# A change to a kernel

A Trainium2 kernel in Tile. Each change is traced through the code before it is run; then its result is given, and at the end why.

## The inputs

From the reference program:

~~~python
D_MODEL = 1024
BATCH = 1
SEQ = 512
DEPTH = 2
GRID_W = 64
CTX_LEN = 256
HEAD_DIM = 64
MIX_GROUP_WIDTH = D_MODEL // 2
ROPE_THETA = 10000.0
BLOCK_Q = 128
NORM_EPS = 1e-6
NEG_INF = -1e30
MLP_HIDDEN = 4 * D_MODEL
A_HEADS = MIX_GROUP_WIDTH // HEAD_DIM
A_KV_HEADS = A_HEADS // 4
B_HEADS = MIX_GROUP_WIDTH // HEAD_DIM
B_WIDTH = B_HEADS * HEAD_DIM
B_DECAY_LORA = 64
B_AAA_LORA = 64
B_GATE_LORA = 128
B_GN_EPS = 64e-5
B_IN = 3 * B_WIDTH + 2 * B_DECAY_LORA + 2 * B_AAA_LORA + B_GATE_LORA
C_HEADS = MIX_GROUP_WIDTH // HEAD_DIM
C_KV_HEADS = C_HEADS // 4
WINDOW = 128
D_HEAD_DIM = 64
D_HEADS = MIX_GROUP_WIDTH // D_HEAD_DIM
D_INNER = D_HEADS * D_HEAD_DIM
D_GROUPS = 2
D_STATE = 128
D_CONV = 5
D_XBC = D_INNER + 2 * D_GROUPS * D_STATE
CHUNK = 128
N_EVEN = (DEPTH + 1) // 2
N_ODD = DEPTH // 2
AB_SIZES = (A_HEADS * HEAD_DIM, A_KV_HEADS * HEAD_DIM, A_KV_HEADS * HEAD_DIM, B_IN)
AB_IN = sum(AB_SIZES)
CD_IN = sum(CD_SIZES)
F32 = jnp.float32
~~~

The reference program's inputs, by name, type and shape:

~~~text
x: float32 [1, 512, 1024]
c: float32 [1, 1024]
ctx: float32 [1, 256, 1024]
c_ctx: float32 [1024]
w_mod: float32 [2, 1024, 6144]
b_mod: float32 [2, 6144]
norm_mix: float32 [2, 1024]
norm_mlp: float32 [2, 1024]
w_out: float32 [2, 1024, 1024]
mlp_w1: float32 [2, 1024, 4096]
mlp_w2: float32 [2, 4096, 1024]
final_norm: float32 [1024]
ab_w_in: float32 [1, 1024, 2688]
a_q_norm: float32 [1, 64]
a_k_norm: float32 [1, 64]
b_mu_prev: float32 [1, 1920]
b_mu_next: float32 [1, 1920]
b_w0: float32 [1, 2, 512]
b_w2: float32 [1, 2, 64, 512]
b_a0: float32 [1, 2, 512]
b_a2: float32 [1, 2, 64, 512]
b_g2: float32 [1, 128, 512]
b_k_k: float32 [1, 512]
b_k_a: float32 [1, 512]
b_r_k: float32 [1, 8, 64]
b_ln_w: float32 [1, 512]
b_ln_b: float32 [1, 512]
cd_w_in: float32 [1, 1024, 2320]
c_sink: float32 [1, 8]
d_conv_w: float32 [1, 5, 1024]
d_conv_b: float32 [1, 1024]
d_dt_bias: float32 [1, 2, 8]
d_A_log: float32 [1, 2, 8]
d_D: float32 [1, 8]
d_norm_w: float32 [1, 512]
~~~

## The kernel

This version passes the check below. Parts that the changes do not touch are left out, as marked.

~~~python
import math
from contextlib import ExitStack
import numpy as np
import concourse.bass as bass
import concourse.tile as tile
from concourse import mybir
from concourse._compat import with_exitstack
F32 = mybir.dt.float32
F32R = mybir.dt.float32r
AF = mybir.ActivationFunctionType
ALU = mybir.AluOpType
AX = mybir.AxisListType
PSUM = bass.MemoryType.PSUM
DRAM = bass.MemoryType.DRAM
P = 128
D = 1024
KT = 8
NCTX = 256
NLAT = 512
NT = NCTX + NLAT
NTT = NT // P
MLPG = 8
EPS = 1e-6
GN_EPS = 64e-5
DECAY = math.exp(-0.5)
C = 32
NCH = NT // C
NB = NT // 64
WINDOW = 128
CTX_SEG = (0, NCTX, 1)
LAT_SEG = (NCTX, NLAT, 0)
HALVES = (slice(0, 64), slice(64, 128))
TILES = ((0, 1, 2, 3, 4, 5), (1, 0, 5, 4, 3, 2))
BLOCKS = (tuple(range(NB)), (3, 2, 1, 0, 11, 10, 9, 8, 7, 6, 5, 4))
F1_ORDER = ["B0", "B1", "C0", "C1", "x0", "x1", "x2", "x3", "k", "v", "q0", "q1", "q2", "q3"]
CONV_INDEX = {n: i for i, n in enumerate(["x0", "x1", "x2", "x3", "B0", "B1", "C0", "C1"])}
F_ORDER = ["wd", "ad", "gd"] + [f"{n}{p}" for p in range(4) for n in "krv"]
F_INDEX = {n: i for i, n in enumerate(
    ["r0", "r1", "r2", "r3", "k0", "k1", "k2", "k3", "v0", "v1", "v2", "v3", "wd", "ad", "gd"])}
class Cols:
    def __init__(self):
        self.at, self.parts, self.n = {}, [], 0
    def add(self, name, a):
        a = np.asarray(a)
        a = a.reshape(P, -1)
        self.at[name] = (self.n, a.shape[1])
        self.parts.append(a)
        self.n += a.shape[1]
    def array(self):
        return np.ascontiguousarray(np.concatenate(self.parts, axis=1))
def feat(a):
    a = np.asarray(a)
    a = a.reshape(a.shape[:-1] + (a.shape[-1] // P, P))
    return np.moveaxis(a, -1, 0).reshape(P, -1)
def constants():
    f = np.float32
    c = Cols()
    p = np.arange(P)
    c.add("ident", np.eye(P, dtype=f))
    c.add("ones", np.ones((P, P), f))
    same = (p[:, None] // 64 == p[None, :] // 64).astype(f)
    c.add("blk", same)
    c.add("blk2", (p[:, None] // 64 == np.arange(2)[None, :]).astype(f))
    d = p % 64
    partner = p + np.where(d % 32 < 16, 16, -16)
    perm = np.zeros((P, P), f)
    perm[partner, p] = 1
    c.add("perm", perm)
    tok = np.arange(NLAT)
    inv = (f(10000.0) ** (-np.arange(16, dtype=f) / f(16))).astype(f)
    pos = np.where((d < 32)[:, None], (tok // 64)[None, :], (tok % 64)[None, :]).astype(f)
    ang = pos * inv[d % 16][:, None]
    c.add("cos", np.cos(ang).astype(f))
    c.add("sin", (np.sin(ang) * np.where(d % 32 < 16, -1, 1)[:, None]).astype(f))
    s = p % 32
    t = np.arange(32)
    head, slot = p // 64, (p // 32) % 2
    own = (head[:, None] == np.arange(2)[None, :])[:, :, None]
    for dr in (0, 1):
        isk = slot == dr
        sgn = np.where(isk, 1.0, -1.0).astype(f)
        if dr == 0:
            inc, exc = t[None, :] >= s[:, None], t[None, :] > s[:, None]
        else:
            inc, exc = t[None, :] <= s[:, None], t[None, :] < s[:, None]
        c.add(f"rmask{dr}", (own * inc[:, None, :] * sgn[:, None, None]).astype(f))
        c.add(f"kmask{dr}", (own * (exc & isk[:, None])[:, None, :]).astype(f))
        c.add(f"sgn{dr}", sgn)
        c.add(f"umask{dr}", (~isk).astype(f)[:, None])
    c.add("abmask", (t[None, :] > s[:, None]).astype(f))
    m, n = p[:, None], p[None, :]
# ... lines 92 to 118 left out
    def rows(a):
        return np.broadcast_to(np.asarray(a).reshape(1, -1), (P, np.asarray(a).size))
# ... lines 121 to 125 left out
QPERM = np.concatenate([np.concatenate([np.arange(64) + 64 * h, np.arange(64) + 64 * (h + 4)]) for h in range(4)])
YPERM = np.arange(512).reshape(2, 2, 2, 64).transpose(0, 2, 1, 3).reshape(-1)
def tiles_k(w):
    k, n = w.shape
    return np.ascontiguousarray(w.reshape(k // P, P, n // P, P).transpose(2, 1, 0, 3).reshape(n // P, P, k))
def pack(i):
# ... lines 132 to 142 left out
    off = {n: 768 + P * F_INDEX[n] for n in F_INDEX}
    cols = [np.arange(off[n], off[n] + P) for n in F_ORDER]
    cols += [512 + np.arange(P), 640 + np.arange(P)]
    cols.append(QPERM)
    o["win0"] = tiles_k(w[:, np.concatenate(cols)])
    w = i["cd_w_in"][0]
    cols = [1792 + np.arange(512), 1280 + np.arange(512), 512 + np.arange(256), QPERM]
    o["win1"] = tiles_k(w[:, np.concatenate(cols)])
    o["winz"] = np.ascontiguousarray(w[:, 768:1280].reshape(2, 4, P, 2, 256).transpose(3, 0, 2, 1, 4).reshape(2, 2, P, 1024))
    o["windt"] = np.ascontiguousarray(w[:, 2304:].reshape(KT, P, 16).transpose(1, 0, 2).reshape(P, KT * 16))
    rows = [np.concatenate([QPERM, 512 + n]) for n in (YPERM, np.arange(512))]
    o["wout"] = np.stack([tiles_k(i["w_out"][l][rows[l]]) for l in range(2)])
    o["w1"] = np.stack([tiles_k(i["mlp_w1"][l]) for l in range(2)])
# ... lines 156 to 158 left out
AMODS = [1,2]
BMODS = []
INVS = 'VGV'
MODS = [1]*30
FILL = '[[],[q_[3]],[q_[2]],[aqk,avv,q_[0],q_[1]]]'
@with_exitstack
def tile_trunk(ctx: ExitStack, tc: tile.TileContext, t: dict, out, cc: Cols, pc: Cols):
    nc = tc.nc
    V, A, G, T = nc.vector, nc.scalar, nc.gpsimd, nc.tensor
    def pool(name, bufs=1, space=bass.MemoryType.SB, stack=ctx, side="left"):
        waits = "pool" if space == DRAM else "tile"
        return stack.enter_context(tc.tile_pool(name=name, bufs=bufs, space=space, side=side, reuse_waits=waits))
    uid = [0]
    def u(s):
        uid[0] += 1
        return f"{s}_{uid[0]}"
    cp = pool("const")
    wp = pool("weights")
    dr = pool("dram", 1, DRAM)
    cst = cp.tile([P, cc.n], F32, name="cst")
    par = cp.tile([P, pc.n], F32, name="par")
    nc.sync.dma_start(par, t["par"])
    nc.scalar.dma_start(cst[:, 0:256], t["const"][:, 0:256])
    def K(name, a=0, n=None):
        s, w = cc.at[name]
        return cst[:, s + a:s + (w if n is None else a + n)]
    def Q(name, a=0, n=None):
        s, w = pc.at[name]
        return par[:, s + a:s + (w if n is None else a + n)]
    ident, ones = K("ident"), K("ones")
    banks = {}
    def psum_pool(stack, side="left", **tags):
        for tag, v in tags.items():
            banks[tag] = v if isinstance(v, str) else (pool(u(f"ps_{tag}"), 1, PSUM, stack, side),) + v + (tag,)
    def psum(tag, name):
        if isinstance(banks[tag], str):
            tag = banks[tag]
        v = banks[tag]
        if isinstance(v, list):
            v.append(v.pop(0))
            v = v[0]
        p, bufs, n, tag = v
        return p.tile([P, 512 * n], F32, tag=tag, name=u(name), bufs=bufs)
    def split(hi, lo, src, lo_eng=None):
        A.activation(out=hi, in_=src, func=AF.Copy)
        (lo_eng or V).tensor_tensor(out=lo, in0=src, in1=hi.bitcast(F32), op=ALU.subtract)
    def weight(src, n=1024, pool=None):
        raw = wp.tile([P, 1024], F32, tag="wraw", name=u("wraw"), bufs=3)[:, 0:n]
        nc.sync.dma_start(raw, src)
        hi = (pool or wp).tile([P, 1024], F32R, tag="whi", name=u("whi"), bufs=3 if pool else 2)[:, 0:n]
        lo = (pool or wp).tile([P, 1024], F32R, tag="wlo", name=u("wlo"), bufs=3 if pool else 2)[:, 0:n]
        split(hi, lo, raw)
        return hi, lo
    SEGS = (CTX_SEG, LAT_SEG)
    def cols2(seg):
        return slice(256 + seg[0], 256 + seg[0] + seg[1])
    class Split:
        def __init__(self, tags, name):
            self.parts = {s[0]: psum(tag, name)[:, 0:s[1]] for tag, s in zip(tags, SEGS)}
        def __call__(self, s):
            return self.parts[s[0]]
    def part(ps, s):
        return ps(s) if isinstance(ps, Split) else ps[:, cols2(s)]
    def tokens(s):
        return slice(s[0], s[0] + s[1])
    def product(items, xh, xl, ks, segs, first=True, last=True, k0=0):
        n = len(ks)
        for sg in segs:
            for j, k in enumerate(ks):
                for ps, (wh, wl), w0 in items:
                    c = slice(w0 + 128 * (k0 + j), w0 + 128 * (k0 + j + 1))
                    for q, (a, b) in enumerate(((wh, xh), (wh, xl), (wl, xh))):
                        for s in sg:
                            T.matmul(part(ps, s), lhsT=a[:, c], rhs=b[:, k, s[0]:s[0] + s[1]],
                                     start=first and j == 0 and q == 0, stop=last and j == n - 1 and q == 2)
    def sigmoid(out, in_, tmp, halfbias=None):
        A.activation(out=tmp, in_=in_, func=AF.Tanh, scale=0.5, **({} if halfbias is None else {"bias": halfbias}))
        V.tensor_scalar(out=out, in0=tmp, scalar1=1.0, scalar2=0.5, op0=ALU.add, op1=ALU.mult)
    mhalf = cp.tile([P, 48], F32, name="mhalf")
    V.memset(mhalf, -0.5)
    def rsqrt(out, in_, scale, eps, n):
        V.tensor_scalar(out=out, in0=in_, scalar1=scale, scalar2=eps, op0=ALU.mult, op1=ALU.add)
        G.tensor_tensor(out=out, in0=out, in1=mhalf[:, 0:n], op=ALU.pow)
    modp = pool("mod")
    modT = modp.tile([P, 2, 48, 2], F32, name="modT")
    cs = modp.tile([P, KT, 32], F32, name="cs")
    V.memset(cs, 0.0)
    csg = modp.tile([P, KT * 2], F32, name="csg")
# ... lines 247 to 249 left out
    def modulation(l, j, small=None, tags=("mod", "s")):
        ps = psum(tags[0], "mod")
        for k in range(KT):
            for n in range(2):
                if small is None:
                    wm = wp.tile([P, 1024], F32, tag="wraw", name=u("wmod"), bufs=3)
                    nc.sync.dma_start(wm, t["wmod"][3 * l + j - 1, k, n])
                for m in range(2):
                    r, c = 64 * n + 32 * m, slice(512 * m, 512 * m + 512)
                    if small is not None:
                        half = small.tile([P, 512], F32, tag="wm", name=u("wmod"), bufs=2)
# ... lines 261 to 264 left out
        if small is None:
            rows = wp.tile([P, 1024], F32, tag="wraw", name=u("mrows"), bufs=3)[:, 0:512]
        else:
            rows = small.tile([P, 512], F32, tag="wm", name=u("mrows"), bufs=2)
# ... lines 269 to 277 left out
    def first_modulation(q, np_):
        ps = psum("mod", "mod")
        for kp in range(KT // 2):
            wm = np_.tile([P, 1024], F32, tag="wm", name=u("wmod"), bufs=6)
# ... lines 282 to 287 left out
        rows = np_.tile([P, P], F32, tag="mrows", name=u("mrows"), bufs=2)
# ... lines 289 to 296 left out
    def steps(*gens):
        for g in gens:
            for _ in g:
                yield
    def advance(gen):
        next(gen, None)
    def norm_scale(l, which, wname, a=None, k=0, n=KT):
        if a is None:
            a = modp.tile([P, KT, 2], F32, name=u("nscale"))
        V.scalar_tensor_tensor(out=a[:, k:k + n], in0=modT[:, l, 8 * which + k:8 * which + k + n, :], scalar=1.0,
                               in1=Q(wname, 8 * l + k, n).unsqueeze(2).to_broadcast([P, n, 2]),
                               op0=ALU.add, op1=ALU.mult)
        return a
    def mod(l, which, k, v):
        return modT[:, l, 8 * which + k, v:v + 1]
    onesr = cp.tile([P, P], F32R, name="onesr")
    V.tensor_copy(out=onesr, in_=ones)
    def add_squares(np_, acc, x, k, s, eng=G):
        ts = slice(s[0], s[0] + s[1])
        if k == 0:
            A.activation(out=acc[:, ts], in_=x[:, k, ts], func=AF.Square)
            return
        sq = np_.tile([P, NT], F32, tag="nsq", name=u("nsq"), bufs=2)
        A.activation(out=sq[:, ts], in_=x[:, k, ts], func=AF.Square)
        (V if k == KT - 1 else eng).tensor_tensor(out=acc[:, ts], in0=acc[:, ts], in1=sq[:, ts], op=ALU.add)
    def rms_rows(np_, acc, s, tag):
# ... lines 323 to 326 left out
        r = np_.tile([P, 4], F32, tag="nr", name=u("nr"))[:, 0:n]
        rsqrt(r, pr[:, 0:2 * n:2], 1.0 / D, EPS, n)
        rr = [np_.tile([P, 4], F32R, tag=f"nr{j}", name=u("nrs"))[:, 0:n] for j in (0, 1)]
        split(rr[0], rr[1], r)
        dg = np_.tile([P, 2, 4, P], F32R, tag="ndiag", name=u("ndiag"))
# ... lines 332 to 338 left out
    def norm_tile(np_, x, bc, a, l, shift, hh, hl, s, k, eng):
        ts = slice(s[0], s[0] + s[1])
        y = np_.tile([P, NT], F32, tag="ny", name=u("ny"), bufs=2)[:, ts]
        V.scalar_tensor_tensor(out=y, in0=x[:, k, ts], scalar=a[:, k, s[2]:s[2] + 1], in1=bc, op0=ALU.mult, op1=ALU.mult)
        A.activation(out=hh[:, k, ts], in_=y, func=AF.Identity, bias=mod(l, shift, k, s[2]))
        if eng is V:
            V.scalar_tensor_tensor(out=hl[:, k, ts], in0=y, scalar=mod(l, shift, k, s[2]),
                                   in1=hh[:, k, ts].bitcast(F32), op0=ALU.add, op1=ALU.subtract)
        else:
            G.tensor_scalar(out=y, in0=y, scalar1=mod(l, shift, k, s[2]), scalar2=None, op0=ALU.add)
            G.tensor_tensor(out=hl[:, k, ts], in0=y, in1=hh[:, k, ts].bitcast(F32), op=ALU.subtract)
    def norm_mod(np_, x, acc, a, l, shift, hh, hl, s, tag):
        bc = rms_rows(np_, acc, s, tag)
        for k in range(KT):
            norm_tile(np_, x, bc, a, l, shift, hh, hl, s, k, G if s[2] else V)
    s0 = ctx.enter_context(ExitStack())
    qD = dr.tile([5, P, NT], F32, name="qD")
    vaD = dr.tile([P, NTT, P], F32, name="vaD")
    arD = [dr.tile([NTT, P, 4, 256], F32, name=f"arD{d}") for d in (0, 1)]
    kbD = [dr.tile([NTT, P, 4, 256], F32, name=f"kbD{d}") for d in (0, 1)]
    vD = dr.tile([NT, 2, 4, 64], F32, name="vD")
    g1D = dr.tile([4, P, NT], F32, name="g1D")
    g2D = dr.tile([4, P, NT], F32, name="g2D")
    oD = dr.tile([KT, P, NT], F32, name="oD")
    ttD = dr.tile([3, P, 1024], F32, name="ttD")
    rwp = pool("rwkv", stack=s0)
    DD = [rwp.tile([P, 4, NCH], F32, name=f"DD{d}") for d in (0, 1)]
    sq8 = rwp.tile([P, NTT, 8], F32, name="sq8")
    with ExitStack() as sa:
        psum_pool(sa, w=(3, 1), l=(3, 1), s=(1, 1), mod=(1, 1))
        hp_ = pool("h", stack=sa, side="right")
        hh = hp_.tile([P, KT, NT], F32R, name="hh")
        hl = hp_.tile([P, KT, NT], F32R, name="hl")
        muc = rwp.tile([P, 15], F32, name="muc")
        V.tensor_tensor(out=muc, in0=Q("mup"), in1=Q("mun"), op=ALU.add)
        V.tensor_scalar(out=muc, in0=muc, scalar1=-1.0, scalar2=1.0, op0=ALU.mult, op1=ALU.add)
        with ExitStack() as sx:
            xp = pool("x0", stack=sx)
            x0 = xp.tile([P, KT, NT], F32, name="x0")
            with tc.high_priority():
                for k in range(KT):
                    (nc.sync if k % 2 else nc.scalar).dma_start(x0[:, k, :], t["x"][:, k * NT:(k + 1) * NT])
                acc = xp.tile([P, NT], F32, name="acc0")
# ... lines 382 to 384 left out
                rb = xp.tile([P, NT], F32, name="rb")
                for s, tag in zip(SEGS, ("s", "l")):
                    A.activation(out=rb[:, s[0]:s[0] + s[1]], in_=rms_rows(xp, acc, s, tag), func=AF.Copy)
            a0 = modp.tile([P, KT, 2], F32, name="nscale")
# ... lines 389 to 405 left out
        lor = aq.tile([P, 1024], F32, tag="lor", name="lor", bufs=1)
        nc.scalar.dma_start(lor, t["lora"][0:2].rearrange("a p n -> p a n"))
        g2w = ap.tile([P, 512], F32, name="g2w")
        nc.scalar.dma_start(g2w, t["lora"][2])
        LORA = {"w2": lor[:, 0:512], "a2": lor[:, 512:1024], "g2": g2w}
        scan = aq.tile([P, 256], F32, tag="scan", name="scan", bufs=1)
        G.memset(scan, 1.0)
        G.memset(scan[:, ::C], 0.0)
        wah = ap.tile([P, 2, 8], F32, name="wah")
        for n, nm in enumerate(("w0", "a0")):
            V.tensor_scalar(out=wah[:, n], in0=Q(nm), scalar1=0.5, scalar2=None, op0=ALU.mult)
        kac = ap.tile([P, 4], F32, name="kac")
        V.tensor_scalar(out=kac, in0=Q("ka"), scalar1=-1.0, scalar2=1.0, op0=ALU.mult, op1=ALU.add)
        def project(*ns):
            items = [(Split("ww", "win"), weight(t["win0"][n]), 0) for n in ns]
            product(items, hh, hl, range(KT), (SEGS,) if len(ns) == 1 else [(s,) for s in SEGS])
            for _ in ns:
                for _ in range(MODS[ns[0]]):
                    advance(mods)
            return items[0][0] if len(ns) == 1 else [i[0] for i in items]
        mods = steps(*(modulation(0, j) for j in AMODS))
        def shifted(n, name, bufs=2, ps=None, copy=False):
# ... lines 428 to 430 left out
            f = ap.tile([P, NT], F32, tag=name, name=u(name), bufs=bufs)
# ... lines 432 to 441 left out
        def tile_of(ps, i):
            s = SEGS[i >= NCTX // P]
            return ps(s)[:, P * i - s[0]:P * i - s[0] + P]
        def token_sums(ps, c, sq):
            for i in range(NTT):
                T.matmul(ps[:, c + 2 * i:c + 2 * i + 2], lhsT=sq[:, P * i:P * i + P], rhs=K("blk2"), start=True, stop=True)
        def token_broadcast(r, name):
            e = temp("tbc").rearrange("p (i h e) -> p i h e", i=NTT, h=2)
            V.tensor_copy(out=e, in_=r.rearrange("p (i h) -> p i h", h=2).unsqueeze(3).to_broadcast([P, NTT, 2, 64]))
            ps = Split("ll", name)
            for i in range(NTT):
                T.matmul(tile_of(ps, i), lhsT=e[:, i, :, :].rearrange("p h e -> p (h e)"), rhs=ident, start=True, stop=True)
            return ps
        def temp(name):
            return aq.tile([P, NT], F32, tag="temp", name=u(name), bufs=3)
# ... lines 457 to 464 left out
        def lora(wname, d, p, src):
            ps = Split("ll", "lora")
            r = slice(64 * d, 64 * d + 64)
            for s in SEGS:
                T.matmul(ps(s), lhsT=LORA[wname][r, P * p:P * p + P], rhs=src[r, s[0]:s[0] + s[1]], start=True, stop=True)
            return ps
        def ch(x):
            return x.rearrange("p (c t) -> p c t", t=C)
        ks, kks, rs_, vs = {}, {}, {}, {}
        def load_k(p):
# ... lines 475 to 479 left out
            kr = aq.tile([P, 12], F32, tag="kr", name=u("kr"), bufs=2)
            rsqrt(kr, kps[:, 0:12], 1.0, 1e-12, 12)
            kk = ap.tile([P, NT], F32, tag="kk", name=u("kk"), bufs=2)
# ... lines 483 to 487 left out
        def load_r(p):
            rs_[p] = shifted(4 + 3 * p, "fr", 2)
        def load_v(p):
            v = vs[p] = shifted(5 + 3 * p, "fv", 2)
            vt = temp("vt").rearrange("p (i c) -> p i c", c=P)
            pv = Split("ll", "vt")
            for i in range(NTT):
                T.transpose(tile_of(pv, i), v[:, P * i:P * i + P], ident)
            for s in SEGS:
                A.activation(out=vt.rearrange("p i c -> p (i c)")[:, tokens(s)], in_=pv(s), func=AF.Copy)
            for h in (0, 1):
                nc.sync.dma_start(vD[:, h, p, :].rearrange("(i q) e -> q i e", q=P), vt[:, :, 64 * h:64 * h + 64])
        def body(p, d, kd, mats):
            k, kk, r = ks[p], kks[p], rs_[p]
            sg = ap.tile([P, NT], F32, tag="sg", name=u("sg"), bufs=2)
# ... lines 503 to 506 left out
            a = ap.tile([P, NT], F32, tag="aa", name=u("aa"), bufs=2)
# ... lines 508 to 511 left out
            kd_ = ap.tile([P, NT], F32, tag="kd", name=u("kd"), bufs=2)
# ... lines 513 to 518 left out
            e = ap.tile([P, NCH, C + 1], F32, tag="e", name=u("e"), bufs=2)
            ei = ap.tile([P, NCH, C + 1], F32, tag="ei", name=u("ei"), bufs=1)
# ... lines 521 to 525 left out
            ar = ap.tile([P, NCH, 2, C], F32, tag="ar", name=u("ar"), bufs=2)
            kb = ap.tile([P, NCH, 2, C], F32, tag="kb", name=u("kb"), bufs=2)
# ... lines 528 to 541 left out
        def tail(p, kd):
# ... lines 543 to 545 left out
            rkb = ap.tile([P, P], F32, tag="rkb", name=u("rkb"), bufs=1)
# ... lines 547 to 563 left out
        INV = [eval(q) for q in INVS]
        def inverse(g, eng):
            m, tmp = (aq.tile([P, n], F32, tag=tag, name=u(nm), bufs=1)
# ... lines 567 to 581 left out
        def triangles(p, mats):
# ... lines 583 to 594 left out
            while c0 < NCH:
                g, at = divmod(NCH * p + c0, 32)
                n = min(32 - at, (n0 if c0 < n0 else NCH) - c0)
                if at == 0:
                    abm[g] = aq.tile([P, 32, 32], F32, tag="abm", name=u("abm"), bufs=2)
# ... lines 600 to 606 left out
        def attention_qk(n, nm, j):
            ps = project(n)
            dst = aq.tile([P, NT], F32, tag="qf", name=u("qf"), bufs=1)
# ... lines 610 to 615 left out
            rr = aq.tile([P, 12], F32, tag="kr", name=u("rr"), bufs=2)
# ... lines 617 to 631 left out
        def attention_v():
            ps = project(16)
            vraw = temp("vraw")
            for s in SEGS:
                A.activation(out=vraw[:, tokens(s)], in_=ps(s), func=AF.Copy)
            pv = Split("ll", "vtok")
            for i in range(NTT):
                T.transpose(tile_of(pv, i), vraw[:, P * i:P * i + P], ident)
            vt = temp("vtok")
            for s in SEGS:
                A.activation(out=vt[:, tokens(s)], in_=pv(s), func=AF.Copy)
            nc.scalar.dma_start(vaD.rearrange("p i c -> p (i c)"), vt)
        def attention_q(j):
            return lambda: attention_qk(17 + j, "qn", j)
# ... lines 646 to 665 left out
        for _ in mods:
            pass
    with ExitStack() as sb:
        psum_pool(sb, sc=(1, 2), pt=(2, 1), po=(1, 1), ch=(1, 1), zy=(2, 1))
        tp = pool("attention", stack=sb, side="right")
        bq = pool("b2", stack=sb)
        bp = pool("b", stack=sb)
        kh = tp.tile([P, 2, NT], F32R, name="kh")
        kl = tp.tile([P, 2, NT], F32R, name="kl")
        vtok = tp.tile([P, NTT, P], F32, name="vtok")
        nc.sync.dma_start(vtok, vaD)
        for g in (0, 1):
            kraw = wp.tile([P, 1024], F32R, tag="whi", name=u("kraw"), bufs=2)[:, 0:NT].bitcast(F32)
            for o in HALVES:
                nc.sync.dma_start(kraw[o], qD[4][HALVES[g]])
            split(kh[:, g], kl[:, g], kraw)
        kbd = [bq.tile([P, 4, 2, P], F32, name=f"kbd{n}") for n in range(3)]
        ari = [bq.tile([P, 4, 2, P], F32, name=f"ari{n}") for n in range(3)]
        vms = [[bq.tile([P, 2, 4, 64], F32, name=f"vm{d}{n}") for n in range(2)] for d in (0, 1)]
# ... lines 685 to 687 left out
        ard = [bp.tile([P, 4, 2, 2, 64], F32, name=f"ard{n}") for n in range(5)]
        for n in range(3):
            G.memset(kbd[n], 0.0)
            V.tensor_tensor(out=ari[n].rearrange("p a c n -> p (a c) n")[:, :, 64:128], in0=ident[:, 0:64].unsqueeze(1).to_broadcast([P, 8, 64]),
                            in1=ident[:, 64:128].unsqueeze(1).to_broadcast([P, 8, 64]), op=ALU.add)
        for n in range(5):
            G.memset(ard[n], 0.0)
        tt = bp.tile([P, 3, 32, 32], F32, name="tt")
        for g in range(3):
            nc.sync.dma_start(tt[:, g].rearrange("p a b -> p (a b)"), ttD[g])
        dds = bp.tile([P, 2 * NB, 2, 4], F32, name="dds")
        dsel = bp.tile([P, NB, 2, 4, 2], F32, name="dsel")
        G.tensor_copy(out=dds[:, 0:23, 0, :], in_=DD[0][:, :, 0:23].rearrange("p a n -> p n a"))
        G.tensor_copy(out=dds[:, 0:7, 1, :], in_=DD[1][:, :, 6::-1].rearrange("p a n -> p n a"))
        G.tensor_copy(out=dds[:, 7:23, 1, :], in_=DD[1][:, :, 23:7:-1].rearrange("p a n -> p n a"))
        G.memset(dsel, 1.0)
        for d in (0, 1):
            G.tensor_copy(out=dsel[:, 1:NB, d, :, d], in_=dds[:, 1:2 * NB - 1:2, d, :])
            G.tensor_copy(out=dsel[:, :, d, :, 1 - d], in_=dds[:, 0:2 * NB:2, d, :])
        yacc = bp.tile([P, NTT, 2, 4, 64], F32, name="yacc")
        seen = set()
        turn = [0]
        def prepare(b):
            blk = [BLOCKS[d][b] for d in (0, 1)]
            vm = [vms[d][b % 2] for d in (0, 1)]
            ars, zs, xvs = [], [], []
            ld = []
            for d in (0, 1):
                n = turn[0]
                turn[0] += 1
                i, c = blk[d] // 2, P * (blk[d] % 2)
                kb, ar, bd = kbd[n % 3], ari[n % 3], ard[n % 5]
                nc.sync.dma_start(ar[:, :, :, 0:64], arD[d][i][:, :, c:c + P].rearrange("q a (c n) -> q a c n", c=2))
                for h in (0, 1):
                    r = HALVES[h]
                    nc.sync.dma_start(kb[r, :, :, 64 * h:64 * h + 64], kbD[d][i, r, :, c:c + P].rearrange("q a (c n) -> q a c n", c=2))
                    v = vD[64 * blk[d]:64 * blk[d] + 64, h].rearrange("(j q) a e -> q j (a e)", j=2)
                    for j in (0, 1):
                        s = 32 * (2 * h + d)
                        nc.sync.dma_start(vm[d][s:s + 32, j].rearrange("q a e -> q (a e)"), v[:, 1 - j if d else j, :])
                ld.append((kb, ar))
                ars.append(bd)
                zs.append(bp.tile([P, 4, 2, P], F32, tag="z", name=u("z"), bufs=4))
            def run():
                zks = {}
                for d in (0, 1):
                    kb, ar = ld[d]
                    for h in (0, 1):
                        r = HALVES[h]
                        G.tensor_tensor(out=ars[d][r, :, :, :, 32 * h:32 * h + 32].rearrange("p a c s t -> p (a c) s t"),
                                        in0=ar[r, :, :, 0:64].rearrange("p a c (s t) -> p (a c) s t", s=2),
                                        in1=dsel[r, b, d].rearrange("p a c -> p (a c)").unsqueeze(2).unsqueeze(3).to_broadcast([64, 8, 2, 32]),
                                        op=ALU.mult)
                    for m in (0, 1):
                        ps = psum("zy", "z")
                        for a in (0, 1):
                            for c in (0, 1):
                                T.matmul(ps[:, P * (2 * a + c):P * (2 * a + c) + P], lhsT=kb[:, 2 * m + a, c, :], rhs=ar[:, 2 * m + a, c, :],
                                         start=True, stop=True)
                        pv = ps.rearrange("p (n x) -> p n x", x=P)
                        z = zs[d][:, 2 * m:2 * m + 2].rearrange("p a c x -> p (a c) x")
                        zk = bq.tile([P, 4, 64], F32, tag="zk", name=u("zk"), bufs=4)
                        for dst, c0, nm in ((zk, 32, "kmask"), (z[:, :, 0:64], 0, "rmask")):
                            V.tensor_tensor(out=dst.rearrange("p n (h t) -> p n h t", h=2),
                                            in0=pv[:, :, c0:c0 + 32].unsqueeze(2).to_broadcast([P, 4, 2, 32]),
                                            in1=K(f"{nm}{d}").rearrange("p (h t) -> p h t", h=2).unsqueeze(1).to_broadcast([P, 4, 2, 32]), op=ALU.mult)
                        A.activation(out=z[:, :, 64:128], in_=pv[:, :, 64:128], func=AF.Copy, scale=K(f"sgn{d}"))
                        zks[d, m] = zk
                        yield
                for j in (0, 1):
                    px = psum("zy", "xv")
                    for d in (0, 1):
                        c = 1 - j if d else j
                        for a in range(4):
                            T.matmul(px[64 * d:64 * d + 64, 64 * a:64 * a + 64], lhsT=zks[d, a // 2][:, 2 * (a % 2) + c, :], rhs=vm[d][:, j, a, :],
                                     start=True, stop=True, tile_position=(0, 64 * d))
                    xv = bq.tile([P, 256], F32, tag="xv", name=u("xv"), bufs=4)
                    A.activation(out=xv, in_=px[:, 0:256], func=AF.Copy)
                    xvs.append((xv, [v[:, j].rearrange("p a e -> p (a e)") for v in vm]))
                    yield
            return (blk, ars, zs, xvs), run()
        def step(state, n, win, j):
            blk, ars, zs, xvs = win
            cl = (j, 1 - j)
            if state is not None and n < 2 * NB - 1:
                old = bp.tile([P, 2, 4, 64], F32, tag="old", name=u("old"), bufs=1)
                G.tensor_tensor(out=old.rearrange("p d a e -> p (d a) e"), in0=state.rearrange("p d a e -> p (d a) e"),
                                in1=dds[:, n - 1].rearrange("p d a -> p (d a)").unsqueeze(2).to_broadcast([P, 8, 64]), op=ALU.mult)
            idx = [2 * blk[d] + cl[d] for d in (0, 1)]
            xv, vm = xvs[j]
            hd = [(a, d, h) for a in range(4) for d in (0, 1) for h in (0, 1)]
            if state is not None:
                px = psum("ch", "x")
                for d in (0, 1):
                    for a in range(4):
                        T.matmul(px[64 * d:64 * d + 64, 64 * a:64 * a + 64], lhsT=ars[d][:, a, cl[d], 1, :], rhs=state[:, d, a, :],
                                 start=True, stop=True, tile_position=(0, 64 * d))
                xs = bp.tile([P, 256], F32, tag="xs", name=u("xs"), bufs=1)
                V.tensor_tensor(out=xs, in0=px[:, 0:256], in1=xv, op=ALU.add)
# ... lines 787 to 789 left out
            for a, d, h in hd:
                q, w = 2 * d + h, 32 * (2 * h + 1 - d)
                g, k = divmod(NCH * a + idx[d], 32)
                T.matmul(pu[w:w + 32, 64 * a:64 * a + 64], lhsT=tt[32 * q:32 * q + 32, g, :, k], rhs=xs[32 * q:32 * q + 32, 64 * a:64 * a + 64],
                         start=True, stop=True, tile_position=(32 * q, w))
            vu = []
            for d in (0, 1):
                x = bp.tile([P, 4, 64], F32, tag="vu", name=u("vu"), bufs=4)
                V.scalar_tensor_tensor(out=x.rearrange("p a e -> p (a e)"), in0=pu[:, 0:256], scalar=K(f"umask{d}"),
                                       in1=vm[d], op0=ALU.mult, op1=ALU.add)
                vu.append(x)
            if n == 2 * NB - 1:
                return vu, None
            pd = psum("ch", "s")
            for h in (0, 1):
                for d in (0, 1):
                    for a in range(4):
                        r = HALVES[h]
                        T.matmul(pd[r, 256 * d + 64 * a:256 * d + 64 * a + 64], lhsT=zs[d][r, a, cl[d], 64:128], rhs=vu[d][r, a, :],
                                 start=True, stop=True, tile_position=(64 * h, 64 * h))
            new = bp.tile([P, 2, 4, 64], F32, tag="state", name=u("state"), bufs=3)
            flat = new.rearrange("p d a e -> p (d a e)")
            if state is None:
                A.activation(out=flat, in_=pd, func=AF.Copy)
            else:
                V.tensor_tensor(out=flat, in0=pd, in1=old.rearrange("p d a e -> p (d a e)"), op=ALU.add)
            return vu, new
        def outputs(state, win, j, vu):
            blk, ars, zs, _ = win
            py = psum("zy", "y")
            for d in (0, 1):
                c = 1 - j if d else j
                for a in range(4):
                    o = py[64 * d:64 * d + 64, 64 * a:64 * a + 64]
                    if state is not None:
                        T.matmul(o, lhsT=ars[d][:, a, c, 0, :], rhs=state[:, d, a, :], start=True, stop=False, tile_position=(0, 64 * d))
                    T.matmul(o, lhsT=zs[d][:, a, c, 0:64], rhs=vu[d][:, a, :], start=state is None, stop=True, tile_position=(0, 64 * d))
            for d in (0, 1):
                i, c1, c = blk[d] // 2, blk[d] % 2, 1 - j if d else j
                dst = yacc[HALVES[c], i, c1].rearrange("p a e -> p (a e)")
                src = py[HALVES[d], 0:256]
                if (blk[d], c) in seen:
                    V.tensor_tensor(out=dst, in0=src, in1=dst, op=ALU.add)
# ... lines 833 to 835 left out
        def gates(tiles):
            ggs = []
            for i in tiles:
                gg = bp.tile([P, 1024], F32, tag="gg", name=u("gg"), bufs=2).rearrange("p (g a n) -> p g a n", g=2, a=4)
                nc.sync.dma_start(gg[:, 0], g1D[:, :, P * i:P * i + P].rearrange("a q c -> q a c"))
                nc.sync.dma_start(gg[:, 1], g2D[:, :, P * i:P * i + P].rearrange("a q c -> q a c"))
                ggs.append(gg)
            return ggs
        def finish(tiles, ggs):
            n = len(tiles)
            mean = bp.tile([P, 2, 8], F32, tag="mean", name=u("mean"), bufs=1)
            var = bp.tile([P, 2, 8], F32, tag="var", name=u("var"), bufs=1)
            for j, i in enumerate(tiles):
# ... lines 849 to 852 left out
                sq = bp.tile([P, 8, 64], F32, tag="ysq", name=u("ysq"), bufs=1)
# ... lines 854 to 859 left out
            for j, i in enumerate(tiles):
# ... lines 861 to 868 left out
                o = bp.tile([P, 4, P], F32, tag="oy", name=u("oy"), bufs=2)
# ... lines 870 to 876 left out
        def attend(qi, keys):
# ... lines 878 to 880 left out
            qr = wp.tile([P, 1024], F32R, tag="whi", name=u("qr"), bufs=2).bitcast(F32).rearrange("p (g j c) -> p g j c", g=2, j=4)
# ... lines 882 to 884 left out
            qs = wp.tile([P, 1024], F32R, tag="wlo", name=u("qs"), bufs=2).rearrange("p (g j c) -> p g j c", g=2, j=4)
            A.activation(out=qs, in_=qr, func=AF.Copy)
            V.tensor_tensor(out=qs[64:128], in0=qr[64:128], in1=qs[64:128].bitcast(F32), op=ALU.subtract)
            for g in (0, 1):
                r = HALVES[g]
                prob = []
                for j in range(4):
# ... lines 892 to 897 left out
                    st = tp.tile([P, 4], F32, tag="st", name=u("st"), bufs=6)
# ... lines 899 to 901 left out
                    pr = tp.tile([P, NT], F32, tag="prob", name=u("prob"), bufs=5)
# ... lines 903 to 908 left out
                for kt in range(kt0, kt1):
# ... lines 910 to 912 left out
                    pts = tp.tile([P, 512], F32, tag="pts", name=u("pts"), bufs=2)
# ... lines 914 to 919 left out
            o = tp.tile([P, 4, P], F32, tag="oa", name=u("oa"), bufs=1)
# ... lines 921 to 951 left out
        for at, j in BMODS:
            fill.insert(at, modulation(0, j, tags=("po", "pt")))
        attention = steps(*fill)
        for _ in range(40):
            advance(attention)
        state_mixing(attention)
        for _ in attention:
# ... lines 959 to 961 left out
    xl = xlp.tile([P, KT, NLAT], F32, name="xl")
    xc = xlp.tile([P, KT, NCTX], F32, name="xc")
    def hpair(hp):
        return [hp.tile([P, KT, NT], F32R, tag=n, name=u(n)) for n in ("hh", "hl")]
    def dpair(mp, n):
        return [mp.tile([P, 4, NT], F32R, tag=f"d{n % 2}{p}", name=u(f"d{p}")) for p in "hl"]
    class Stream:
        def __getitem__(self, ix):
            p, k, ts = ix
            if ts.start < NCTX:
                assert ts.stop <= NCTX
                return xc[p, k, ts]
            return xl[p, k, slice(ts.start - NCTX, ts.stop - NCTX)]
    x = Stream()
    class Latent:
        def __init__(self, t):
            self.t = t
        def __getitem__(self, ix):
            p, k, ts = ix
            return self.t[p, k, slice(ts.start - NCTX, ts.stop - NCTX)]
    def update(l, which, x, ps, m, segs):
        for s in segs:
            xs = x[:, m, s[0]:s[0] + s[1]]
            V.scalar_tensor_tensor(out=xs, in0=ps[:, cols2(s)], scalar=mod(l, which, m, s[2]), in1=xs, op0=ALU.mult, op1=ALU.add)
    def output_projection(l, x, half, pair, segs, then=None):
        for m in range(KT):
            w = weight(t["wout"][l, m][:, 512 * half:512 * half + 512], 512)
            ps = psum("w", "wout")
            product([(ps, w, 0)], *pair, range(4), (segs,))
            update(l, 2, x, ps, m, segs)
            if then:
                then(m)
    def load_o(mp, pair, half, segs):
        for s in segs:
            ts = slice(s[0], s[0] + s[1])
            for k in range(4):
                o = mp.tile([P, NT], F32, tag="relu", name=u("oload"), bufs=2)[:, 0:s[1]]
                nc.sync.dma_start(o, oD[4 * half + k][:, ts])
                split(pair[0][:, k, ts], pair[1][:, k, ts], o)
    def mlp(mp, md, l, x, segs, hh, hl, parts, square, then, side=iter(())):
        t0, t1 = segs[0][0], segs[-1][0] + segs[-1][1]
        ts = slice(t0, t1)
        for g in range(MLPG):
            dh, dl = dpair(md, g)
            for js in ((0, 1), (2,), (3,)) if g == 0 else ((0,), (1,), (2,), (3,)):
# ... lines 1007 to 1011 left out
                for j, it in zip(js, items):
                    r = mp.tile([P, NT], F32, tag="relu", name=u("relu"), bufs=2)
# ... lines 1014 to 1029 left out
    LATS = ((256, 256, 0), (512, 256, 0))
    hps = ctx.enter_context(ExitStack())
    hp = pool("hpair", stack=hps, side="right")
    with ExitStack() as sc:
# ... lines 1034 to 1040 left out
        acc = mp.tile([P, NT], F32, name="acc")
# ... lines 1042 to 1052 left out
        def to_next(s):
            if not nxt:
                for _ in mods:
                    pass
                nxt.extend((norm_scale(1, 1, "nmix"), *hpair(hp)))
            norm_mod(mp, x, acc, nxt[0], 1, 0, *nxt[1:], s, "s" if s[0] == 0 else "mod")
        mlp(mp, md, 0, x, SEGS, hh, hl, SEGS, lambda m, s: add_squares(mp, acc, x, m, s), to_next, mods)
        hh, hl = nxt[1:]
    LAT = (LAT_SEG,)
# ... lines 1062 to 1065 left out
    with ExitStack() as sh:
        psum_pool(sh, w=(2, 2), l="pt", s="pt")
        sp = pool("l1", stack=sh)
        def temp(name):
            return sp.tile([P, NT], F32, tag="temp", name=u(name), bufs=3)
        def project(segs, *ns):
            items = [(psum("w", "win"), weight(t["win1"][n]), 0) for n in ns]
            product(items, hh, hl, range(KT), (segs,) if len(ns) == 1 else [(s,) for s in segs])
            return [i[0] for i in items]
        cw = sp.tile([P, 48], F32, name="cw")
# ... lines 1076 to 1092 left out
        def to_tokens(src, dst, tag="l"):
            for j, m in ((0, 512), (512, 256)) if tag == "l" else ((0, NT),):
                o = 0 if tag == "l" else 256
                ps = psum(tag, "tok")
                for c in range(0, m, P):
                    T.transpose(ps[:, o + c:o + c + P], src[:, j + c:j + c + P], ident)
                A.activation(out=dst[:, j // P:(j + m) // P], in_=ps[:, o:o + m].rearrange("p (i c) -> p i c", c=P), func=AF.Copy)
        q1 = kp.tile([P, 2, 4, NLAT], F32R, name="q1")
        k1h = kp.tile([P, 2, NT], F32R, name="k1h")
        k1l = kp.tile([P, 2, NT], F32R, name="k1l")
        vt1 = kp.tile([P, NTT, P], F32, name="vt1")
        def rotary1(dst, ps):
            raw = temp("rraw")
            A.activation(out=raw[:, NCTX:NT], in_=ps[:, 512:1024], func=AF.Copy)
            pr = psum("l", "rot")
            T.matmul(pr, lhsT=K("perm"), rhs=raw[:, NCTX:NT], start=True, stop=True)
            rs = temp("rs")[:, 0:NLAT]
            V.tensor_tensor(out=rs, in0=pr, in1=K("sin"), op=ALU.mult)
            V.tensor_tensor(out=dst, in0=raw[:, NCTX:NT], in1=K("cos"), op=ALU.mult)
            G.tensor_tensor(out=dst, in0=dst, in1=rs, op=ALU.add)
        pk, pv = project(SEGS, 8, 9)
# ... lines 1114 to 1131 left out
        dtw = sp.tile([P, KT * 16], F32, name="dtw")
        nc.sync.dma_start(dtw, t["windt"])
        dwh = sp.tile([P, KT * 16], F32R, name="dwh")
        dwl = sp.tile([P, KT * 16], F32R, name="dwl")
        split(dwh, dwl, dtw)
        ps = psum("w", "dt")
# ... lines 1138 to 1148 left out
        def small(name):
            return kp.tile(N6, F32, name=name)
        def rows6(name):
            return Q(name).unsqueeze(1).to_broadcast(N6)
# ... lines 1153 to 1165 left out
        am = sp.tile([P, 16], F32, name="am")
# ... lines 1167 to 1173 left out
        sums = pt[:, 0:288].rearrange("p (n i c) -> p n i c", n=3, c=16)
# ... lines 1175 to 1183 left out
        def attend1(qi):
# ... lines 1185 to 1188 left out
            for g in (0, 1):
                r = slice(64 * g, 64 * g + 64)
                prob = []
                for j in range(4):
# ... lines 1193 to 1202 left out
                    st = tp.tile([P, 6], F32, tag="st", name=u("st"), bufs=6)
# ... lines 1204 to 1207 left out
                    pr = tp.tile([P, NT], F32, tag="prob", name=u("prob"), bufs=5)
# ... lines 1209 to 1216 left out
                for m, kt in enumerate(kts):
# ... lines 1218 to 1220 left out
                    pts = tp.tile([P, 512], F32, tag="pts", name=u("pts"), bufs=2)
# ... lines 1222 to 1232 left out
        def go(n):
            for _ in range(n):
                advance(attention)
        zs = xc.rearrange("p k n -> p (k n)").rearrange("p (i c) -> p i c", c=512)
# ... lines 1237 to 1250 left out
        Bf = kp.tile([P, 2, NT], F32, name="Bf")
        Cf = kp.tile([P, 2, NLAT], F32, name="Cf")
        Bt = kp.tile([P, NTT, 2, P], F32, name="Bt")
        xt = kp.tile([P, NTT, 4, P], F32, name="xt")
# ... lines 1255 to 1268 left out
    with ExitStack() as si:
# ... lines 1270 to 1273 left out
        neg = sp.tile([P, 2, P], F32R, name="neg")
        unit = sp.tile([P, P], F32R, name="unit")
        for d in (0, 1):
            G.tensor_copy(out=neg[:, d], in_=K(f"neg{d}"))
        G.tensor_copy(out=unit, in_=ident)
        def states():
            for d in (0, 1):
                h = None
                for n, i in enumerate(TILES[d]):
# ... lines 1283 to 1285 left out
                    xw = sp.tile([P, 8, 64], F32, tag="xw", name=u("xw"), bufs=2)
# ... lines 1287 to 1291 left out
                    new = sp.tile([P, 8, 64], F32, tag=f"hs{d}{n}", name=u("hs"), bufs=1)
# ... lines 1293 to 1299 left out
        def own(i):
# ... lines 1301 to 1304 left out
            cb = sp.tile([P, 2, P], F32, tag="cb", name=u("cb"), bufs=2)
# ... lines 1306 to 1308 left out
            for d in (0, 1):
                x_ = sp.tile([P, 8, 64], F32, tag="xd", name=u("xd"), bufs=3)
                V.tensor_tensor(out=x_, in0=xh, in1=dt[:, i, 8 * d:8 * d + 8].unsqueeze(2).to_broadcast([P, 8, 64]), op=ALU.mult)
                xd.append(x_)
            y = ys[i] = sp.tile([P, 512], F32, tag="y", name=u("y"), bufs=2)
            G.tensor_tensor(out=y.rearrange("p (h e) -> p h e", e=64), in0=xh, in1=Q("dskip").unsqueeze(2).to_broadcast([P, 8, 64]), op=ALU.mult)
            py = psum("yd", "yd")
            for g in (0, 1):
                for d in (0, 1):
                    pr = psum("ss", "seg")
                    e = sp.tile([P, 4, P], F32, tag="seg", name=u("seg"), bufs=3)
# ... lines 1320 to 1335 left out
        def rest(i):
            ts = slice(P * (i - 2), P * (i - 2) + P)
            y = ys[i]
            for d in (0, 1):
# ... lines 1340 to 1342 left out
                yo = sp.tile([P, 8, 64], F32, tag="yo", name=u("yo"), bufs=2)
# ... lines 1344 to 1347 left out
            ss = sp.tile([P, 2], F32, tag="ss", name=u("ss"), bufs=2)
            for g in (0, 1):
                sq = sp.tile([P, 256], F32, tag="gsq", name=u("gsq"), bufs=1)
# ... lines 1351 to 1358 left out
            o = sp.tile([P, 4, P], F32, tag="oa", name=u("oy"), bufs=2)
# ... lines 1360 to 1364 left out
        def beside(a, b, n):
            for _ in a:
                for _ in range(n):
                    advance(b)
                yield
        todo, before = states(), iter(())
# ... lines 1371 to 1378 left out
        for _ in before:
            go(1)
        for _ in attention:
# ... lines 1382 to 1387 left out
    with ExitStack() as se:
# ... lines 1389 to 1393 left out
        acc = mp.tile([P, NT], F32, name="acc1")
# ... lines 1395 to 1400 left out
        def to_out(s):
            ts = slice(s[0] - NCTX, s[0] - NCTX + s[1])
            bc = rms_rows(mp, acc, s, "s" if s[0] == NCTX else "mod")
            for k in range(KT):
                V.scalar_tensor_tensor(out=xl[:, k, ts], in0=xl[:, k, ts], scalar=Q("fin", k, 1), in1=bc, op0=ALU.mult, op1=ALU.mult)
                nc.sync.dma_start(out[:, k, ts], xl[:, k, ts])
        mlp(mp, md, 1, x, LAT, hh, hl, LATS, lambda m, s: add_squares(mp, acc, x, m, s), to_out)
_INS = ("x", "const", "par", "lora", "wmod", "wmod0", "win0", "win1", "winz", "windt", "wout", "w1", "w2")
def kernel(**inputs):
# ... lines 1410 to 1414 left out
    for name in _INS:
        a = packed[name]
        arrays[f"in_{name}_dram"] = a
        t[name] = nc.dram_tensor(f"in_{name}_dram", a.shape, mybir.dt.from_np(a.dtype), kind="ExternalInput").ap()
    out = nc.dram_tensor("out_0_dram", (P, KT, NLAT), F32, kind="ExternalOutput").ap()
# ... lines 1420 to 1425 left out
~~~

## The check

Each version is built for the chip and then run in the instruction-level simulator with its race detector on. The run must end, and the outputs must be finite and agree with the reference within bounds. A version can fail by a data race, a semaphore race, a deadlock, NaN or inf, wrong values, a read of memory that it has not written, or a refusal by the build. The simulator fills memory that was never written with NaN and refuses most reads of bytes that still belong to an earlier tile. Tile gives a tile its slot at its first write; tiles of one tag take their slots in the order in which the code first writes them, while other ready work may be reordered; a deadlock over slots is found when the kernel is built.

## Change 1, to the kernel above

~~~diff
--- before.py
+++ after.py
@@ -74,9 +74,9 @@
     c.add("sin", (np.sin(ang) * np.where(d % 32 < 16, -1, 1)[:, None]).astype(f))
     s = p % 32
     t = np.arange(32)
-    head, slot = p // 64, (p // 32) % 2
-    own = (head[:, None] == np.arange(2)[None, :])[:, :, None]
+    slot = (p // 32) % 2
     for dr in (0, 1):
+        own = ((p // 64 ^ dr)[:, None] == np.arange(2)[None, :])[:, :, None]
         isk = slot == dr
         sgn = np.where(isk, 1.0, -1.0).astype(f)
         if dr == 0:
@@ -158,9 +158,9 @@
     return o
 AMODS = [1,2]
 BMODS = []
-INVS = 'VGV'
 MODS = [1]*30
 FILL = '[[],[q_[3]],[q_[2]],[aqk,avv,q_[0],q_[1]]]'
+INVS = 'VGV'
 @with_exitstack
 def tile_trunk(ctx: ExitStack, tc: tile.TileContext, t: dict, out, cc: Cols, pc: Cols):
     nc = tc.nc
@@ -679,7 +679,7 @@
             for o in HALVES:
                 nc.sync.dma_start(kraw[o], qD[4][HALVES[g]])
             split(kh[:, g], kl[:, g], kraw)
-        kbd = [bq.tile([P, 4, 2, P], F32, name=f"kbd{n}") for n in range(3)]
+        kbd = [bq.tile([P, 4, 2, 64], F32, name=f"kbd{n}") for n in range(3)]
         ari = [bq.tile([P, 4, 2, P], F32, name=f"ari{n}") for n in range(3)]
         vms = [[bq.tile([P, 2, 4, 64], F32, name=f"vm{d}{n}") for n in range(2)] for d in (0, 1)]
         for d in (0, 1):
@@ -687,7 +687,6 @@
                 G.memset(vms[d][n], 0.0)
         ard = [bp.tile([P, 4, 2, 2, 64], F32, name=f"ard{n}") for n in range(5)]
         for n in range(3):
-            G.memset(kbd[n], 0.0)
             V.tensor_tensor(out=ari[n].rearrange("p a c n -> p (a c) n")[:, :, 64:128], in0=ident[:, 0:64].unsqueeze(1).to_broadcast([P, 8, 64]),
                             in1=ident[:, 64:128].unsqueeze(1).to_broadcast([P, 8, 64]), op=ALU.add)
         for n in range(5):
@@ -718,12 +717,11 @@
                 i, c = blk[d] // 2, P * (blk[d] % 2)
                 kb, ar, bd = kbd[n % 3], ari[n % 3], ard[n % 5]
                 nc.sync.dma_start(ar[:, :, :, 0:64], arD[d][i][:, :, c:c + P].rearrange("q a (c n) -> q a c n", c=2))
+                nc.sync.dma_start(kb, kbD[d][i][:, :, c:c + P].rearrange("q a (c n) -> q a c n", c=2))
                 for h in (0, 1):
-                    r = HALVES[h]
-                    nc.sync.dma_start(kb[r, :, :, 64 * h:64 * h + 64], kbD[d][i, r, :, c:c + P].rearrange("q a (c n) -> q a c n", c=2))
                     v = vD[64 * blk[d]:64 * blk[d] + 64, h].rearrange("(j q) a e -> q j (a e)", j=2)
                     for j in (0, 1):
-                        s = 32 * (2 * h + d)
+                        s = 32 * (2 * (h ^ d) + d)
                         nc.sync.dma_start(vm[d][s:s + 32, j].rearrange("q a e -> q (a e)"), v[:, 1 - j if d else j, :])
                 ld.append((kb, ar))
                 ars.append(bd)
@@ -738,13 +736,18 @@
                                         in0=ar[r, :, :, 0:64].rearrange("p a c (s t) -> p (a c) s t", s=2),
                                         in1=dsel[r, b, d].rearrange("p a c -> p (a c)").unsqueeze(2).unsqueeze(3).to_broadcast([64, 8, 2, 32]),
                                         op=ALU.mult)
-                    for m in (0, 1):
-                        ps = psum("zy", "z")
-                        for a in (0, 1):
-                            for c in (0, 1):
-                                T.matmul(ps[:, P * (2 * a + c):P * (2 * a + c) + P], lhsT=kb[:, 2 * m + a, c, :], rhs=ar[:, 2 * m + a, c, :],
-                                         start=True, stop=True)
-                        pv = ps.rearrange("p (n x) -> p n x", x=P)
+                for m in (0, 1):
+                    pz = [psum("zy", "z") for _ in (0, 1)]
+                    for a in (0, 1):
+                        for c in (0, 1):
+                            for d in (0, 1):
+                                kb, ar = ld[d]
+                                for h in (0, 1):
+                                    o = HALVES[h ^ d]
+                                    T.matmul(pz[d][o, P * (2 * a + c):P * (2 * a + c) + P], lhsT=kb[HALVES[h], 2 * m + a, c, :],
+                                             rhs=ar[HALVES[h], 2 * m + a, c, :], start=True, stop=True, tile_position=(64 * h, 64 * (h ^ d)))
+                    for d in (0, 1):
+                        pv = pz[d].rearrange("p (n x) -> p n x", x=P)
                         z = zs[d][:, 2 * m:2 * m + 2].rearrange("p a c x -> p (a c) x")
                         zk = bq.tile([P, 4, 64], F32, tag="zk", name=u("zk"), bufs=4)
                         for dst, c0, nm in ((zk, 32, "kmask"), (z[:, :, 0:64], 0, "rmask")):
@@ -788,7 +791,7 @@
                 xs = xv
             pu = psum("ch", "u")
             for a, d, h in hd:
-                q, w = 2 * d + h, 32 * (2 * h + 1 - d)
+                q, w = 2 * d + h, 32 * (2 * (h ^ d) + 1 - d)
                 g, k = divmod(NCH * a + idx[d], 32)
                 T.matmul(pu[w:w + 32, 64 * a:64 * a + 64], lhsT=tt[32 * q:32 * q + 32, g, :, k], rhs=xs[32 * q:32 * q + 32, 64 * a:64 * a + 64],
                          start=True, stop=True, tile_position=(32 * q, w))
@@ -801,12 +804,12 @@
             if n == 2 * NB - 1:
                 return vu, None
             pd = psum("ch", "s")
-            for h in (0, 1):
+            for a in range(4):
                 for d in (0, 1):
-                    for a in range(4):
-                        r = HALVES[h]
-                        T.matmul(pd[r, 256 * d + 64 * a:256 * d + 64 * a + 64], lhsT=zs[d][r, a, cl[d], 64:128], rhs=vu[d][r, a, :],
-                                 start=True, stop=True, tile_position=(64 * h, 64 * h))
+                    for h in (0, 1):
+                        r, o = HALVES[h ^ d], HALVES[h]
+                        T.matmul(pd[o, 256 * d + 64 * a:256 * d + 64 * a + 64], lhsT=zs[d][r, a, cl[d], 64:128], rhs=vu[d][r, a, :],
+                                 start=True, stop=True, tile_position=(64 * (h ^ d), 64 * h))
             new = bp.tile([P, 2, 4, 64], F32, tag="state", name=u("state"), bufs=3)
             flat = new.rearrange("p d a e -> p (d a e)")
             if state is None:
~~~

### Trace

1. The hunks, in order.
- `constants`: `own` moves into the `dr` loop and becomes `(p // 64 ^ dr) == arange(2)`; it touches `rmask{dr}` and `kmask{dr}`.
- `INVS` moves two lines down.
- `kbd` shrinks from `[P, 4, 2, 128]` to `[P, 4, 2, 64]` in pool `bq`.
- `G.memset(kbd[n], 0.0)` is removed.
- `prepare`: one DMA fills `kb`; the `vm` row becomes `32 * (2 * (h ^ d) + d)`.
- `run`: the `z` matmuls split by head into 64-row tiles; two `zy` tiles `pz[0]`, `pz[1]` are live together.
- `step`: `w` of `pu` uses `h ^ d`.
- `step`: the `pd` loops are reordered; input rows are `HALVES[h ^ d]`, output rows `HALVES[h]`.

2. Constants. In Python `//` binds tighter than `^`, so `own` is 1 where `(p // 64) ^ dr` equals the head. For `dr = 1`, partitions 0-63 belong to head 1. The shape is still `[128, 2, 1]`. `isk`, `sgn` and `umask` depend on `slot` only. `head` is gone; the rest of `constants` is left out, so a later use of it cannot be checked. `INVS` is read inside `tile_trunk`, after the module has defined it.

3. Is `kb` fully written without the memset? The source `kbD[d][i][:, :, c:c + P]` rearranged is `[128, 4, 2, 64]`, the whole shape of `kb`. Each row is 512 bytes, contiguous. The memset carried only the zero blocks and a write-before-DMA wait on `kbd`; both lose their purpose. The pool shrinks by 3 × 2048 bytes per partition.

4. Values of `z`. Before, `kb` was block-diagonal, so output half h was `kb[HALVES[h]]ᵀ · ar[HALVES[h]]`. Now `lhsT` is `[64, 64]`, `rhs` is `[64, 128]`, and the same product lands on `HALVES[h ^ d]`. Columns 64:128 of `ar` hold the stacked identity, which both halves read as a 64×64 identity. Row position `64 * h` matches the operand start, and column position `64 * (h ^ d)` matches the output start. For `(a, c)` from (0,0) to (1,1), columns 0:128 up to 384:512 are written on both halves, so `pv` is read only where written. All matmuls have `start=True, stop=True`, so no accumulation is cut.

5. Does direction 1 stay consistent downstream?
- `vm[1]`: h=0 goes to rows 96:128, h=1 to rows 32:64. Both have slot 1, where `isk` holds, and `own` gives head 0 to half 1. The other rows keep the zeros of the memset on `vms`.
- `px` ("xv"): it contracts over all 128 partitions of `zks` and `vm[d]`, both swapped; output rows stay in `(h t)` order, so `xs` and `tt` with `q = 2d + h` are untouched.
- `pu`: (d,h) = (0,0) gives w=32, (0,1) 96, (1,0) 64, (1,1) 0. All four quadrants are written. For d=1, w=64 is half 1, slot 0, where `umask1` is 1, and it holds head 0.
- `pd`: rows `HALVES[h ^ d]` of `zs` and `vu` hold head h and the result goes to `HALVES[h]`, so `state`, `dds` and `ars` keep their layout.
- `outputs`: `zs[d][:, a, c, 0:64]` against `vu[d]` contracts over 128 swapped partitions, with `rmask` choosing the head.
The arithmetic agrees throughout.

6. Slots of `zy`, with `zy=(2, 1)`: two slots of one bank. `pz[0]` and `pz[1]` take both at the first `(a, c)`. Each is released by its two `V.tensor_tensor` reads and one `A.activation`. These need a `zk` slot (`bufs=4`) and a `z` slot (`bufs=4`); a window still makes four `zk` and two `z`, as before.

7. The `yield` sits between the readers of `pz[0]` and those of `pz[1]`. Can interleaved code block on a slot? `outputs` takes `psum("zy", "y")` there: it needs the slot of `pz[0]`, whose readers are already traced. A second `y` would need the slot of `pz[1]` or that of the first `y`; the readers of `pz[1]` need only finished matmuls and free `zk`/`z` slots. The `zk` of the previous window is released by its `xv` matmuls, traced earlier. A `z` slot of two windows back is released by its `outputs`; the order is set in `state_mixing`, which is left out. The printed lines show no cycle, and the count of yields is unchanged: four, then two.

8. PSUM banks under row tiling. The Trainium skill, page "PSUM — Partial Sum Buffer", states that different column tiles may use one bank together on disjoint partitions, that different row tiles may not use one bank at the same time without software ordering, and that the measured collision was in one bank × quadrant. The issue order for one `(a, c)` is:
- d=0, h=0: row 0, `pz[0]`, partitions 0-63
- d=0, h=1: row 64, `pz[0]`, partitions 64-127
- d=1, h=0: row 0, `pz[1]`, partitions 64-127
- d=1, h=1: row 64, `pz[1]`, partitions 0-63
Does one bank × quadrant see two row tiles? In `pz[0]` partitions 0-63 always come from row 0 and 64-127 from row 64; in `pz[1]` it is the reverse, and fixed for all four trips. Within one tile, no quadrant mixes row tiles. Across reuse of a slot, the reads by VectorE and ScalarE stand between the writers. The pairs in one bank differ in column tile and in quadrant.

9. The same question for `pd`, a single bank `[128, 512]` from `ch=(1, 1)`. For a=0:
- d=0, h=0: row 0, partitions 0-63, columns 0:64
- d=0, h=1: row 64, partitions 64-127, columns 0:64
- d=1, h=0: row 64, partitions 0-63, columns 256:320
- d=1, h=1: row 0, partitions 64-127, columns 256:320
Partitions 0-63 of this bank are now written by row tile 0 (first matmul) and row tile 64 (third matmul). Partitions 64-127 are written by row 64 and then row 0. In the passing code the position was `(64 * h, 64 * h)`, so each quadrant had one row tile. The pattern repeats for a=1, 2, 3, and a=1's first matmul (row 0, partitions 0-63) follows two places after a row-64 write to the same quadrants.

10. What orders these writes? The columns are disjoint, so no data dependency joins them; Tile gives two TensorE instructions queue order only. The Trainium skill, page "TensorE: Matmul & The Clock Gate", states that matmuls start and end in program order but that those on different row groups run concurrently, a few nanoseconds apart. The third matmul shares a column tile with the first and a row tile with the second, which may delay it in the array, but no semaphore in the code makes it wait. Each writes 64 fp32 columns, well above the four at which the collision was measured. The two row tiles write one bank × quadrant unordered.

11. `pu`: each quadrant `w` still receives one row tile `32 * q` (32←0, 96←32, 64←64, 0←96) for every `a`, so no new mixing arises there.

12. Weighing. Shapes, positions and values agree, `kb` is fully written, and no slot cycle shows in the printed lines. The `pd` matmuls put two row tiles into one bank × quadrant, on the first `step` (n=0, where `state is None` still reaches `pd`) and on every later one but the last. The remaining doubt is whether this is treated as a conflict when the two matmuls share a column tile, and whether it is caught at build or at run. The forecast is a PSUM bank conflict between TensorE writes into `pd`, reported as a data race.

Verdict before the run: it fails with a data race (chance of passing: 36 in 100).

### Result

The version failed with a data race.

~~~text
PsumBankConflict: PSUM bank conflict (core 0): PE WRITE(s_586_3862) and the earlier PE WRITE(s_586_3862) both use PSUM bank 5, partitions 0-31, and nothing orders them: the earlier instruction is PE instruction #1860 and engine PE is only synchronized with PE instructions through #1851. PSUM collision: two Tensor Engine matmuls from different row tiles (stationary operands at SBUF partitions 0 and 64, tiling mode 64x64) write the same PSUM bank quadrant (partitions 0-63 and 0-63) without ordering. The PE array runs different row tiles of one tiling mode concurrently; on trn2 this is NRT error 1004 (PSUM_COLLISION) at 4 or more fp32 columns per matmul and silently wrong sums at 1-2 columns.
Prior Instruction I-3863 :  PE Matmult wait:S[DVE_49]>=475 out=[dt.float32@s_586_3862_set:[[512, 64], [1, 64]]] in=[dt.float32@vu_584_3858_set:[[256, 64], [1, 64]], dt.float32@z_567_3741_set+64:[[1024, 64], [1, 64]]] start_tensor_calc=True stop_tensor_calc=True tile_size=(64, 64) tile_position=(0, 0) 
Current Instruction I-3865 :  PE Matmult out=[dt.float32@s_586_3862_set+256:[[512, 64], [1, 64]]] in=[dt.float32@vu_585_3860_set+16384:[[256, 64], [1, 64]], dt.float32@z_568_3748_set+65728:[[1024, 64], [1, 64]]] start_tensor_calc=True stop_tensor_calc=True tile_size=(64, 64) tile_position=(64, 0) 
~~~

## Trying a fix

Trace step 9 found this. I-3863 (d=0, h=0, `tile_position=(0, 0)`) and I-3865 (d=1, h=0, `(64, 0)`) both write `pd` in bank 5, and PE is synchronized only through #1851, before #1860. A repair must keep each quadrant of a bank to one row tile.

~~~diff
--- before.py
+++ after.py
@@ -804,17 +804,18 @@
             if n == 2 * NB - 1:
                 return vu, None
-            pd = psum("ch", "s")
+            pd = [psum(tag, "s") for tag in ("ch", "zy")]
             for a in range(4):
                 for d in (0, 1):
                     for h in (0, 1):
                         r, o = HALVES[h ^ d], HALVES[h]
-                        T.matmul(pd[o, 256 * d + 64 * a:256 * d + 64 * a + 64], lhsT=zs[d][r, a, cl[d], 64:128], rhs=vu[d][r, a, :],
+                        T.matmul(pd[d][o, 64 * a:64 * a + 64], lhsT=zs[d][r, a, cl[d], 64:128], rhs=vu[d][r, a, :],
                                  start=True, stop=True, tile_position=(64 * (h ^ d), 64 * h))
             new = bp.tile([P, 2, 4, 64], F32, tag="state", name=u("state"), bufs=3)
-            flat = new.rearrange("p d a e -> p (d a e)")
-            if state is None:
-                A.activation(out=flat, in_=pd, func=AF.Copy)
-            else:
-                V.tensor_tensor(out=flat, in0=pd, in1=old.rearrange("p d a e -> p (d a e)"), op=ALU.add)
+            for d in (0, 1):
+                flat = new[:, d].rearrange("p a e -> p (a e)")
+                if state is None:
+                    A.activation(out=flat, in_=pd[d][:, 0:256], func=AF.Copy)
+                else:
+                    V.tensor_tensor(out=flat, in0=pd[d][:, 0:256], in1=old[:, d].rearrange("p a e -> p (a e)"), op=ALU.add)
             return vu, new
         def outputs(state, win, j, vu):
~~~

With one bank per direction, partitions 0-63 of `pd[0]` see only row 0 and of `pd[1]` only row 64; the upper halves are reversed. The bank total stays eight, since `pd[1]` borrows a `zy` slot. The new risk is a slot cycle with `pz`, `xv` and `y`, because `state_mixing` is left out. Any `pz` ahead of `pd[1]` also stands ahead of that step's `y`, which already built, so a cycle looks unlikely. Chance of passing: 87 in 100.

The patched version passed the check.

The pass bears out one bank per direction: the swap by `h ^ d` and the loop order over `a`, `d`, `h` stay. It cures the fault, though the patched version was not run on a chip. It gives up a `zy` slot during each update and the single evacuation of `pd`. "A repair must keep each quadrant of a bank to one row tile" is too strict: a wait between the row tiles would also serve.

## Why change 1 failed

The rule is that of the Trainium skill, page "PSUM — Partial Sum Buffer": TensorE writes from different row tiles of one tiling mode into one bank × quadrant collide unless software orders them, and disjoint columns do not help. By the same page the fault is real on a chip too, since each matmul writes 64 fp32 columns, above the four from which error 1004 is raised. Before the change, `tile_position=(64 * h, 64 * h)` gave each half of the bank one row tile.

The trace in hindsight. Steps 9 and 10 decided it, and both hold: step 9 listed the four matmuls for a=0, and step 10 found no wait between them. The failing result settles the doubt of step 12: a shared column tile does not excuse the pair, and the conflict is reported at run. The patched version leaves the `pz` and `pu` matmuls alone and passes, which supports steps 8 and 11 in the simulator, and with them the values of steps 3 to 5. Steps 2 (`constants`), 3 (what fills `kbD`) and 7 (`state_mixing`) rested partly on left-out lines; the memset on `vms` in step 5 shows only in the diff. No second fault showed.

To carry over. When a change alters the row position, the output partitions or the bank of a tiled matmul, list for each PSUM bank which row tile writes each 32-partition quadrant. Matmuls from two row tiles of one tiling mode on one bank × quadrant with no wait between them can collide even when their columns are disjoint.
